# A change to a kernel

A Trainium2 kernel in raw Bass for eight cores. Each change is traced through the code before it is run; then its result is given, and at the end why.

## The inputs

From the reference program:

~~~python
D_MODEL = 1024
BATCH = 16
SEQ = 4096
DEPTH = 1
PLE_DIM = 256
CHUNK = 128
RET_HEADS = 4
RET_V_DIM = D_MODEL // RET_HEADS
RET_QK_DIM = RET_V_DIM // 2
RET_WIDTH = RET_HEADS * RET_V_DIM
SGU_GROUPS = 4
SGU_WIDTH = D_MODEL
SGU_GROUP_DIM = SGU_WIDTH // SGU_GROUPS
ROPE_BASE = 10000.0
NORM_EPS = 1e-6
GN_EPS = 1e-5
IN_SPLITS = (RET_HEADS * RET_QK_DIM, RET_HEADS * RET_QK_DIM, RET_WIDTH, RET_WIDTH,
             SGU_WIDTH, SGU_WIDTH, SGU_WIDTH, D_MODEL, D_MODEL)
IN_WIDTH = sum(IN_SPLITS)
kernel_name = 'hybrid_retention_sgu_block'
def setup_inputs(seed: int = 0) -> dict:
    key = jax.random.key(seed)
    ks = jax.random.split(key, 13)
    f32 = jnp.float32
    nrm = lambda k, shape, scale: jax.random.normal(k, shape, f32) * scale
    return {
        'x': jax.random.normal(ks[0], (BATCH, SEQ, D_MODEL), f32),
        'p': jax.random.normal(ks[1], (DEPTH, BATCH, SEQ, PLE_DIM), f32),
        'w_in': nrm(ks[2], (DEPTH, D_MODEL, IN_WIDTH), D_MODEL ** -0.5),
        'w_ret_out': nrm(ks[3], (DEPTH, RET_WIDTH, D_MODEL), RET_WIDTH ** -0.5),
        'w_sgu_out': nrm(ks[4], (DEPTH, SGU_WIDTH, D_MODEL), SGU_WIDTH ** -0.5),
        'w_out': nrm(ks[5], (DEPTH, D_MODEL, D_MODEL), D_MODEL ** -0.5),
        'sgu_ws': nrm(ks[6], (DEPTH, SGU_GROUPS, CHUNK, CHUNK), CHUNK ** -0.5),
        'sgu_bs': 1.0 + nrm(ks[7], (DEPTH, SGU_GROUPS, CHUNK), 0.01),
        'w_ple_gate': nrm(ks[8], (DEPTH, D_MODEL, D_MODEL), D_MODEL ** -0.5),
        'w_ple_proj': nrm(ks[9], (DEPTH, PLE_DIM, D_MODEL), PLE_DIM ** -0.5),
        'g_mixer': 1.0 + nrm(ks[10], (DEPTH, D_MODEL), 0.05),
        'g_ple': 1.0 + nrm(ks[11], (DEPTH, D_MODEL), 0.05),
        'g_final': 1.0 + nrm(ks[12], (D_MODEL,), 0.05),
    }
~~~

## The kernel

This version passes the check below. Parts that the changes do not touch are left out, as marked.

~~~python
import numpy as np
from contextlib import ExitStack
import concourse.bass as bass
import concourse.mybir as mybir
from concourse.bass_utils import run_bass_kernel_spmd
F32 = mybir.dt.float32
BF16 = mybir.dt.bfloat16
AF = mybir.ActivationFunctionType
ALU = mybir.AluOpType
N_CORES = 8
D = 1024
SEQ = 4096
TOK = 2 * SEQ
ST = 512
NST = TOK // ST
NCH = ST // 128
PLE = 256
NBLK = 24
NRING = 4
NORM_EPS = 1e-6
GN_EPS = 1e-5
OFF_Q, OFF_K, OFF_V, OFF_RG, OFF_SU, OFF_SV, OFF_SG, OFF_MR, OFF_MS = 0, 512, 1024, 2048, 3072, 4096, 5120, 6144, 7168
B_Q, B_K, B_SV, B_SU, B_SG, B_V, B_RG = 0, 1, 2, 4, 6, 8, 10
B_MR0, B_MS0, B_MR1, B_MS1, B_RO1, B_SO1, B_RO0, B_SO0 = 12, 13, 14, 15, 16, 17, 18, 19
B_WO, B_PG = 20, 22
C_DT, C_XI, C_ZF, C_GF, C_GMIX, C_GPLE, C_END = 0, 512, 1024, 1536, 2560, 2568, 2576
W_MASK, W_WST, W_END = 0, 128, 640
MG_PLAN = [(0, 0), (1, 0), (0, 4), (1, 4)]
OR_ORDER = (6, 7, 0, 1, 2, 3)
def v3(ap, a, b):
    return ap.rearrange("p (a b) -> p a b", a=a, b=b)
def psum_groups(nst):
# ... lines 33 to 35 left out
    def take(name):
        nonlocal n
        out.append((name, (0, 5, 6, 7)[n % 4] if ret else n % 8))
        n += 1
# ... lines 40 to 88 left out
        for kind, c in (("d", 0), ("d", 1), ("t", 0), ("d", 2), ("t", 1), ("d", 3), ("t", 2), ("e", 0),
                        ("t", 3), ("e", 1), ("e", 2), ("e", 3)):
# ... lines 91 to 101 left out
def psum_table(nst):
    used = [0] * 8
    table = {}
    for name, k in psum_groups(nst):
        table[name] = (k, used[k])
        used[k] += 1
    return table
def block_last_group(s, b):
    if b < B_SV:
        return ("qk", s, 3, b - B_Q)
    if b < B_SU:
        return ("sv", s, 3, b - B_SV)
    if b < B_SG:
        return ("su", s, 4 * (b - B_SU) + 3)
    if b < B_V:
        return ("sg", s, 4 * (b - B_SG) + 3)
    if b < B_RG:
        return ("v", s, 3, b - B_V)
    if b < B_MR0:
        return ("rg", s, 3, b - B_RG)
    if b < B_RO1:
        return ("mg", s, (b - B_MR0) % 2, 4 * ((b - B_MR0) // 2) + 3)
    if b < B_WO:
        return (("or", "os")[(b - B_RO1) % 2], s, 7 - 4 * ((b - B_RO1) // 2))
    if b < B_PG:
        return ("d", s, 3, b - B_WO)
    return ("eg", s, 3, b - B_PG)
def build_program(decay, nst=NST):
    nc = bass.Bass("TRN2", target_bir_lowering=False)
    x_d = nc.dram_tensor("x", [TOK, D], F32, kind="ExternalInput").ap()
    p_d = nc.dram_tensor("p", [TOK, PLE], F32, kind="ExternalInput").ap()
    wall_d = nc.dram_tensor("wall", [NBLK, 128, 8, 512], F32, kind="ExternalInput").ap()
    wpp_d = nc.dram_tensor("wpp", [128, 2, 1024], F32, kind="ExternalInput").ap()
    cpack_d = nc.dram_tensor("cpack", [128, C_END], F32, kind="ExternalInput").ap()
    wspack_d = nc.dram_tensor("wspack", [128, W_END], F32, kind="ExternalInput").ap()
    cstab_d = nc.dram_tensor("cstab", [8, 128, 3 * 4 * 64], F32, kind="ExternalInput").ap()
    ident_d = nc.dram_tensor("ident", [128, 128], F32, kind="ExternalInput").ap()
    bs2_d = nc.dram_tensor("bs2", [2, 512], F32, kind="ExternalInput").ap()
    out_d = nc.dram_tensor("out", [TOK, D], F32, kind="ExternalOutput").ap()
    wsc_d = nc.dram_tensor("wsc", [NBLK, 128, 8, 512], BF16, kind="Internal").ap()
    with ExitStack() as es:
        E = es.enter_context
        def sb(name, shape, dt):
            return E(nc.sbuf_tensor(name, shape, dt))
        def sem(name):
            return E(nc.semaphore(name))
        def sems(name, n):
            return [sem(f"{name}{i}") for i in range(n)]
        cpk = sb("cpk", [128, C_END], F32)
        ident = sb("identb", [128, 128], BF16)
        wsT = sb("wsT", [128, 512], BF16)
        ones2 = sb("ones2", [2, 128], BF16)
        browr = sb("browr", [2, 4, 512], BF16)
        mh = sb("mh", [128, 8], F32)
        wpp = sb("wppb", [128, 2, 1024], BF16)
        ring = sb("ring", [128, NRING, 8 * 512], BF16)
        Fp = sb("Fp", [128, 4, 1024], F32)
        F2 = sb("F2", [128, 4, 512], F32)
        Xr = sb("Xr", [128, 4, 1024], F32)
        Hp = sb("Hp", [128, 5, 1024], BF16)
        Bp = sb("Bp", [128, 2, 512], BF16)
        sigl = sb("sigl", [128, 8, 512], BF16)
        junk = sb("junk", [128, 1024], BF16)
        hT = sb("hT", [128, 2, 8 * 512], BF16)
        vbuf = sb("vbuf", [128, 4, 1024], BF16)
        gu = sb("gu", [128, 8, 512], BF16)
        qkT = sb("qkT", [128, 8, 512], BF16)
        qxT = sb("qxT", [128, 4, 512], BF16)
# ... lines 170 to 177 left out
        PT = sb("pT", [128, 3, 256], BF16)
        CS = sb("cs", [128, 2, 768], F32)
# ... lines 180 to 187 left out
        bank = [E(nc.psum_tensor(f"bank{i}", [128, 512], F32)) for i in range(8)]
        U = psum_table(nst)
        bank_full = sems("bank_full", 8)
        bank_evac = sems("bank_evac", 8)
        x_in = sems("x_in", 4)
        xr_in = sems("xr_in", 4)
        xr_out = sems("xr_out", 4)
        p_in = sems("p_in", 3)
        cs_in = sems("cs_in", 2)
        ring_in = sems("ring_in", NRING)
        ring_cast = sems("ring_cast", NRING)
        wsc_out = sems("wsc_out", NBLK)
        bs_in, id_in, ws_in, cpk_in, wpp_in = sem("bs_in"), sem("id_in"), sem("ws_in"), sem("cpk_in"), sem("wpp_in")
        const_pool = sem("const_pool")
        const_dve = sem("const_dve")
        a_h, sq_done = sem("a_h"), sem("sq_done")
        ms_done = sem("ms_done")
        a_rstd, d_rstd, e_rstd, sv_rstd, ret_rstd = (sem("a_rstd"), sem("d_rstd"), sem("e_rstd"), sem("sv_rstd"),
                                                     sem("ret_rstd"))
        kz_done, xadd_done, state_zero = sem("kz_done"), sem("xadd_done"), sem("state_zero")
        rope_done, sv_stats, sv_aggr, sv_eps, svn_done = (sem("rope_done"), sem("sv_stats"), sem("sv_aggr"),
                                                          sem("sv_eps"), sem("svn_done"))
        gated, state_done, rt_stats, rt_aggr, ret_eps, rgs_done = (sem("gated"), sem("state_done"), sem("rt_stats"),
                                                                   sem("rt_aggr"), sem("ret_eps"), sem("rgs_done"))
        merged_done, xo_done = sem("merged_done"), sem("xo_done")
        def full(*name):
            k, n = U[name]
            return bank_full[k], n + 1
        def evac(*name):
            k, n = U[name]
            return bank_evac[k], n + 1
        def bankof(*name):
            return bank[U[name][0]]
        def slot_in(s, b):
            k = b % NRING
            if s == 0:
                return ring_cast[k], 16 * (b // NRING + 1)
            return ring_in[k], 16 * ((s - 1) * (NBLK // NRING) + b // NRING + 1)
        def blk(b):
            return v3(ring[:, b % NRING], 8, 512)
        def hTv(s):
            return v3(hT[:, s % 2], 8, 512)
        def sq(kind, s, c):
            first = 4 + 12 * s + (4 if s + 1 < nst else 0)
            return sq_done, {"a": c if s == 0 else 4 + 12 * (s - 1) + c, "d": first + c, "e": first + 4 + c}[kind] + 1
        def cs4(s):
            return CS[:, s % 2].rearrange("p (t c f) -> p t c f", t=3, c=4, f=64)
        def chunk(c):
            return slice(c * 128, (c + 1) * 128)
        def half(hf):
            return slice(hf * 512, (hf + 1) * 512)
        DTm = cpk[:, C_DT:C_XI]
        XIm = v3(cpk[:, C_XI:C_ZF], 4, 128)
        ZFm = cpk[:, C_ZF:C_GF]
        GFm = cpk[:, C_GF:C_GMIX]
        GMIX = cpk[:, C_GMIX:C_GPLE]
        GPLE = cpk[:, C_GPLE:C_END]
        bs2, hi2f, lo2f, hi2 = F2[0:2, 0, :], F2[0:2, 1, :], F2[0:2, 2, :], Bp[0:2, 0, :]
        wsp = Fp[:, 0, :]
        def hp_h(s, c):
            return Hp[:, (20 * s + c) % 5]
        def hp_rot(s, c):
            return Hp[:, (20 * s + 4 + c) % 5]
        def hp_rgs(s, c):
            return Hp[:, (20 * s + 8 + 2 * c) % 5]
        def hp_rn(s, c):
            return Hp[:, (20 * s + 9 + 2 * c) % 5]
        def hp_x1(s, c):
            return Hp[:, (20 * s + 20 + c) % 5]
        block = E(nc.Block())
        @block.tensor
        def _(h):
            def claim(*name):
                k, n = U[name]
                if n > 0:
                    h.wait_ge(bank_evac[k], n)
                return bank[k][:]
            def done(ins, *name):
                ins.then_inc(bank_full[U[name][0]], 1)
            def proj(name, s, c, b):
                hv = hTv(s)
                w = blk(b)
                if c == 0:
                    h.wait_ge(*slot_in(s, b))
                o = claim(*name)
                for kt in range(8):
                    ins = h.matmul(o, lhsT=hv[:, kt, chunk(c)], rhs=w[:, kt, :], start=(kt == 0), stop=(kt == 7))
                done(ins, *name)
            def projT(name, src, b, m):
                w = blk(b)
                o = claim(*name)
                for kt in range(8):
                    ins = h.matmul(o, lhsT=w[:, kt, chunk(m)], rhs=src[:, kt, :], start=(kt == 0), stop=(kt == 7))
                done(ins, *name)
            def transposes(name, src, n):
                pb = claim(*name).bitcast(BF16)
                for k in range(n):
                    ins = h.transpose(out=pb[:, chunk(k)], in_=src[:, chunk(k)], identity=ident[:])
                done(ins, *name)
            def a_tr(s, c):
                h.wait_ge(a_h, 4 * s + c + 1)
                transposes(("at", s, c), hp_h(s, c), 8)
            def ret_s(s, c):
                o = claim("rs", s, c)
                for hd in range(4):
                    ins = h.matmul(o[:, chunk(hd)], lhsT=qkT[:, 4 + hd, chunk(c)], rhs=qkT[:, hd, chunk(c)], start=True, stop=True)
                done(ins, "rs", s, c)
            def ret_a(s, c):
                o = [claim("rr", s, c, 0), claim("rr", s, c, 1)]
                h.wait_ge(*evac("rs", s, c))
                if s % 8 == 0 and c == 0:
                    h.wait_ge(state_zero, 2 * (s // 8) + 2)
# ... lines 300 to 318 left out
            def ret_t(s, c):
                h.wait_ge(*evac("rr", s, c, 1))
                transposes(("rt", s, c), hp_rn(s, c), 8)
            def outp_s(s, dt):
                b = B_SO1 if dt >= 4 else B_SO0
                if dt % 4 == 0:
                    h.wait_ge(*slot_in(s, b))
                projT(("os", s, dt), gu, b, dt % 4)
            def outp_r(s, dt):
                b = B_RO1 if dt >= 4 else B_RO0
                if dt % 4 == 0:
                    h.wait_ge(*slot_in(s, b))
                if dt == 4:
                    for c in range(NCH):
                        h.wait_ge(*evac("rt", s, c))
                projT(("or", s, dt), retT, b, dt % 4)
            def d_st(s, c):
                for hf in range(2):
                    w = blk(B_WO + hf)
                    if c == 0:
                        h.wait_ge(*slot_in(s, B_WO + hf))
                        h.wait_ge(merged_done, 8 * s + 8)
                    o = claim("d", s, c, hf)
                    for kt in range(8):
                        ins = h.matmul(o, lhsT=mergedT[:, kt, chunk(c)], rhs=w[:, kt, :], start=(kt == 0), stop=(kt == 7))
                    done(ins, "d", s, c, hf)
            def d_tr(s, c):
                h.wait_ge(*evac("d", s, c, 0))
                h.wait_ge(*evac("d", s, c, 1))
                transposes(("dt", s, c), hp_x1(s, c), 8)
                i = 4 * s + c
                h.wait_ge(p_in[i % 3], 16 * (i // 3 + 1))
                transposes(("pt", s, c), Pb[:, i % 3], 2)
            def e_st(s, c):
                i = 4 * s + c
                h1 = v3(H1T[:, i % 3], 8, 128)
                pt = v3(PT[:, i % 3], 2, 128)
                h.wait_ge(*evac("dt", s, c))
                h.wait_ge(*evac("pt", s, c))
                for hf in range(2):
                    w = blk(B_PG + hf)
# ... lines 360 to 374 left out
            for s in range(nst):
                nxt = s + 1 < nst
                hv = hTv(s)
                for c in range(NCH):
                    h.wait_ge(*evac("at", s, c))
                    for j in range(2):
                        proj(("qk", s, c, j), s, c, B_Q + j)
# ... lines 382 to 384 left out
                for dt in range(8):
                    if dt % 4 == 0:
                        h.wait_ge(*slot_in(s, B_SU + dt // 4))
                    projT(("su", s, dt), hv, B_SU + dt // 4, dt % 4)
                for dt in range(8):
                    if dt % 4 == 0:
                        h.wait_ge(*slot_in(s, B_SG + dt // 4))
                    projT(("sg", s, dt), hv, B_SG + dt // 4, dt % 4)
                for c in range(NCH):
                    h.wait_ge(rope_done, 4 * s + c + 1)
                    transposes(("qt", s, c), hp_rot(s, c), 8)
                if s == 0:
                    h.wait_ge(const_pool, 2)
                    h.wait_ge(const_dve, 6)
                h.wait_ge(svn_done, 4 * s + 4)
                for dt in range(8):
                    g = dt // 2
                    o = claim("mix", s, dt)
                    h.matmul(o, lhsT=ones2[0:2, :], rhs=browr[0:2, g, :], start=True, stop=False)
                    for c in range(NCH):
                        ins = h.matmul(o[:, chunk(c)], lhsT=vbuf[:, c, chunk(dt)], rhs=wsT[:, chunk(g)], start=False,
                                       stop=(c == NCH - 1))
                    done(ins, "mix", s, dt)
                for c in range(NCH):
                    for hf in range(2):
                        proj(("v", s, c, hf), s, c, B_V + hf)
                for c in range(NCH):
                    for hf in range(2):
                        proj(("rg", s, c, hf), s, c, B_RG + hf)
                for c in range(NCH):
                    h.wait_ge(*evac("qt", s, c))
                    for hf in range(2):
                        h.wait_ge(*evac("v", s, c, hf))
                ret_s(s, 0)
                for c in range(NCH):
# ... lines 420 to 429 left out
                for dt in range(8):
                    h.wait_ge(*evac("mix", s, dt))
                outp_s(s, 4)
                outp_s(s, 5)
# ... lines 434 to 458 left out
        def _(h):
            squares = [0]
            def square(src, st):
                if squares[0] > 0:
                    h.wait_ge(sq_done, squares[0])
                h.activation(out=junk[:], in_=src, func=AF.Square, accum_out=st[:, 0:1]).then_inc(sq_done, 1)
                squares[0] += 1
            def a_sq(s, c):
                h.wait_ge(x_in[c], 16 * (s + 1))
                square(Fp[:, c], st_a[:, c])
            def a_cp(s, c):
                h.wait_ge(a_rstd, 4 * s + c + 1)
                if s > 0:
                    h.wait_ge(*full("rt", s - 1, 3))
                h.activation(out=hp_h(s, c), in_=Fp[:, c], func=AF.Copy, scale=st_a[:, c, 1:2]).then_inc(a_h, 1)
            def est(s, c):
                h.wait_ge(d_rstd, 4 * s + c + 1)
                for hf in range(2):
                    h.wait_ge(*full("eg", s, c, hf))
                    i = 2 * (4 * s + c) + hf
                    if i >= 4:
                        h.wait_ge(xadd_done, i - 3)
                    k, _ = U[("eg", s, c, hf)]
                    h.activation(out=F2[:, i % 4], in_=bank[k][:], func=AF.Sigmoid, scale=st_d[:, c, 1:2]).then_inc(bank_evac[k], 1)
            def est_tail(s, c):
                i = 4 * s + c
                h.wait_ge(xadd_done, 2 * i + 2)
                square(Xr[:, c], st_e[:, c])
            def evict(name, out, func):
                k, _ = U[name]
                h.wait_ge(*full(*name))
                h.activation(out=out, in_=bank[k][:], func=func).then_inc(bank_evac[k], 1)
            def ret_t(s, c):
                k, _ = U[("rt", s, c)]
                h.wait_ge(*full("rt", s, c))
                h.activation(out=retT[:, :, chunk(c)], in_=v3(bank[k][:].bitcast(BF16), 8, 128), func=AF.Copy).then_inc(bank_evac[k], 1)
            for c in range(NCH):
                a_sq(0, c)
            for c in range(NCH):
                a_cp(0, c)
            for s in range(nst):
# ... lines 500 to 508 left out
                for dt in range(8):
                    if dt >= 2:
                        h.wait_ge(gated, 8 * s + dt - 1)
                    elif s > 0:
                        h.wait_ge(*full("rr", s - 1, 3, 1))
                    evict(("sg", s, dt), Bp[:, dt % 2], AF.Silu)
                h.wait_ge(*full("mix", s, 7))
                for c in range(NCH):
                    for hf in range(2):
# ... lines 518 to 539 left out
                def d_sq(c):
                    h.wait_ge(*evac("d", s, c, 0))
                    h.wait_ge(*evac("d", s, c, 1))
                    square(Xr[:, c], st_d[:, c])
                for c in range(NCH):
# ... lines 545 to 554 left out
        def _(h):
            def a_tr(s, c):
                k, _ = U[("at", s, c)]
                h.wait_ge(*full("at", s, c))
                if s >= 2 and c == 0:
                    h.wait_ge(*full("mg", s - 2, 1, 7))
                h.tensor_tensor(out=hTv(s)[:, :, chunk(c)], in0=v3(bank[k][:].bitcast(BF16), 8, 128),
                                in1=GMIX.unsqueeze(2).to_broadcast([128, 8, 128]), op=ALU.mult).then_inc(bank_evac[k], 1)
            def qk(s, c):
                t4 = cs4(s)
# ... lines 565 to 574 left out
                for j in range(2):
                    k, _ = U[("qk", s, c, j)]
                    xv = bank[k][:].rearrange("p (h t f) -> p h t f", h=4, t=2, f=64)
                    hs = slice(4 * j, 4 * j + 4)
                    h.wait_ge(*full("qk", s, c, j))
                    h.tensor_tensor(out=tav[:, hs], in0=xv, in1=cosb, op=ALU.mult)
                    h.tensor_tensor(out=tbv[:, hs, 0, :], in0=xv[:, :, 1, :], in1=nsin, op=ALU.mult)
                    h.tensor_tensor(out=tbv[:, hs, 1, :], in0=xv[:, :, 0, :], in1=psin, op=ALU.mult).then_inc(bank_evac[k], 1)
                h.wait_ge(*evac("qk", s, c, 0))
                h.wait_ge(*evac("qk", s, c, 1))
                h.tensor_tensor(out=hp_rot(s, c), in0=Fp[:, (2 * c) % 4], in1=Fp[:, (2 * c + 1) % 4], op=ALU.add).then_inc(rope_done, 1)
            def qk_tr(s, c):
                k, _ = U[("qt", s, c)]
                tp = v3(bank[k][:].bitcast(BF16), 8, 128)
                h.wait_ge(*full("qt", s, c))
                h.tensor_copy(out=qkT[:, :, chunk(c)], in_=tp)
                h.tensor_tensor(out=qxT[:, :, chunk(c)], in0=tp[:, 0:4, :], in1=XIm, op=ALU.mult).then_inc(bank_evac[k], 1)
            def sv(s, c):
                i = 4 * s + c
                for hf in range(2):
                    h.wait_ge(*evac("sv", s, c, hf))
                    h.bn_stats(out=sv12[:, c, hf * 6:(hf + 1) * 6], in_=Fp[:, c, half(hf)]).then_inc(sv_stats, 1)
                h.wait_ge(sv_stats, 2 * i + 2)
                h.bn_aggr(out=st_sv[:, c, 0:2], in_=sv12[:, c, :].rearrange("p (a b) -> p a b", a=2, b=6)).then_inc(sv_aggr, 1)
                h.wait_ge(sv_aggr, i + 1)
                h.tensor_scalar(out=st_sv[:, c, 2:3], in0=st_sv[:, c, 1:2], scalar1=GN_EPS, scalar2=None, op0=ALU.add).then_inc(sv_eps, 1)
                h.wait_ge(sv_rstd, i + 1)
                if s > 0 and c == 0:
                    h.wait_ge(*full("rk", s - 1, 3, 1))
                h.tensor_scalar(out=vbuf[:, c, :], in0=Fp[:, c], scalar1=st_sv[:, c, 0:1], scalar2=st_sv[:, c, 3:4],
                                op0=ALU.subtract, op1=ALU.mult).then_inc(svn_done, 1)
            def sg(s, dt):
                h.wait_ge(*evac("su", s, dt))
                h.wait_ge(*evac("sg", s, dt))
                h.tensor_tensor(out=gu[:, dt, :], in0=gu[:, dt, :], in1=Bp[:, dt % 2], op=ALU.mult).then_inc(gated, 1)
            def mix(s, dt):
                k, _ = U[("mix", s, dt)]
                h.wait_ge(gated, 8 * s + dt + 1)
                h.wait_ge(*full("mix", s, dt))
                h.tensor_tensor(out=gu[:, dt, :], in0=bank[k][:], in1=gu[:, dt, :], op=ALU.mult).then_inc(bank_evac[k], 1)
            def ret_s(s, c):
                k, _ = U[("rs", s, c)]
                h.wait_ge(*full("rs", s, c))
                if c >= 2:
                    h.wait_ge(*full("rr", s, c - 2, 1))
                h.tensor_tensor(out=Bp[:, c % 2], in0=bank[k][:], in1=DTm, op=ALU.mult).then_inc(bank_evac[k], 1)
            def ret_a(s, c):
                i = 4 * s + c
                kr = [U[("rr", s, c, 0)][0], U[("rr", s, c, 1)][0]]
                kk = [U[("rk", s, c, 0)][0], U[("rk", s, c, 1)][0]]
                par = c % 2
                if s % 8 == 0 and c == 0:
                    h.wait_ge(state_zero, 2 * (s // 8) + 2)
                for hd in range(4):
# ... lines 629 to 631 left out
                    ins = h.scalar_tensor_tensor(out=state32[:, hs], in0=state32[:, hs], scalar=float(decay[hd]),
                                                 in1=bank[kk[hd // 2]][:, (hd % 2) * 256:(hd % 2 + 1) * 256], op0=ALU.mult, op1=ALU.add)
                    if hd % 2:
                        ins.then_inc(bank_evac[kk[hd // 2]], 1)
                h.wait_ge(*evac("rk", s, c, 0))
                h.wait_ge(*evac("rk", s, c, 1))
                h.tensor_copy(out=state_bf[:], in_=state32[:]).then_inc(state_done, 1)
                src = [bank[kr[hd // 2]][:, (hd % 2) * 256:(hd % 2 + 1) * 256] for hd in range(4)]
                for hd in range(4):
                    ins = h.bn_stats(out=rt24[:, par, hd * 6:(hd + 1) * 6], in_=src[hd])
                ins.then_inc(rt_stats, 1)
                h.wait_ge(rt_stats, i + 1)
                for hd in range(4):
                    ins = h.bn_aggr(out=st_mv[:, c, 2 * hd:2 * hd + 2], in_=rt24[:, par, hd * 6:(hd + 1) * 6].unsqueeze(1))
                ins.then_inc(rt_aggr, 1)
                mv2 = st_mv[:, c].rearrange("p (h t) -> p h t", h=4, t=2)
                h.wait_ge(rt_aggr, i + 1)
                h.tensor_scalar(out=st_rs[:, c, 0:4], in0=mv2[:, :, 1], scalar1=GN_EPS, scalar2=None, op0=ALU.add).then_inc(ret_eps, 1)
                h.wait_ge(*evac("rg", s, c, 1))
                h.wait_ge(ret_rstd, i + 1)
                for hd in range(4):
                    hs = slice(hd * 256, (hd + 1) * 256)
                    ins = h.tensor_scalar(out=hp_rgs(s, c)[:, hs], in0=rg[:, c, hs], scalar1=st_rs[:, c, 4 + hd:5 + hd], scalar2=None,
                                          op0=ALU.mult)
                ins.then_inc(rgs_done, 1)
                h.wait_ge(rgs_done, i + 1)
                for hd in range(4):
                    hs = slice(hd * 256, (hd + 1) * 256)
                    ins = h.scalar_tensor_tensor(out=hp_rn(s, c)[:, hs], in0=src[hd], scalar=st_mv[:, c, 2 * hd:2 * hd + 1],
                                                 in1=hp_rgs(s, c)[:, hs], op0=ALU.subtract, op1=ALU.mult)
                    if hd % 2:
                        ins.then_inc(bank_evac[kr[hd // 2]], 1)
            f2 = {}
            order = [("b", 4), ("b", 5), ("b", 6), ("a", 4), ("a", 5), ("a", 6)]
            for dt in OR_ORDER[1:]:
                order += [("b", dt), ("a", dt)]
            merged_at = {dt: i + 1 for i, dt in enumerate((4, 5) + OR_ORDER)}
            for i, key in enumerate(order):
                f2[key] = i % 4, merged_at[order[i - 4][1]] if i >= 4 else 0
            def f2_slot(s, kind, dt):
                i, merged = f2[(kind, dt)]
                if merged:
                    h.wait_ge(merged_done, 8 * s + merged)
                elif s > 0:
                    h.wait_ge(xadd_done, 8 * s)
                return F2[:, i]
            def os_(s, dt):
                k, _ = U[("os", s, dt)]
                sig = sigl[:, 4 + dt, :] if dt < 4 else mergedT[:, dt, :]
                h.wait_ge(*evac("mg", s, 1, dt))
                h.wait_ge(*full("os", s, dt))
                h.tensor_tensor(out=f2_slot(s, "b", dt), in0=bank[k][:], in1=sig, op=ALU.mult).then_inc(bank_evac[k], 1)
            def or_(s, i, dt):
                k, _ = U[("or", s, dt)]
                sig = sigl[:, dt, :] if dt < 4 else mergedT[:, dt - 4, :]
                a_, b_ = f2_slot(s, "a", dt), F2[:, f2[("b", dt)][0]]
                h.wait_ge(*evac("mg", s, 0, dt))
                h.wait_ge(*full("or", s, dt))
                h.tensor_tensor(out=a_, in0=bank[k][:], in1=sig, op=ALU.mult).then_inc(bank_evac[k], 1)
                h.wait_ge(*evac("or", s, dt))
                h.tensor_tensor(out=mergedT[:, dt, :], in0=a_, in1=b_, op=ALU.add).then_inc(merged_done, 1)
            def dst(s, c):
                h.wait_ge(xr_in[c], 16 * (s + 1))
                for hf in range(2):
                    k, _ = U[("d", s, c, hf)]
                    h.wait_ge(*full("d", s, c, hf))
                    h.tensor_tensor(out=hp_x1(s, c)[:, half(hf)], in0=bank[k][:], in1=Xr[:, c, half(hf)], op=ALU.add)
                    h.tensor_tensor(out=Xr[:, c, half(hf)], in0=bank[k][:], in1=Xr[:, c, half(hf)], op=ALU.add).then_inc(bank_evac[k], 1)
            def d_tr(s, c):
                i = 4 * s + c
                k, _ = U[("dt", s, c)]
                h.wait_ge(*full("dt", s, c))
                if i >= 3:
                    h.wait_ge(*full("ep", (i - 3) // 4, (i - 3) % 4, 1))
                h.tensor_tensor(out=v3(H1T[:, i % 3], 8, 128), in0=v3(bank[k][:].bitcast(BF16), 8, 128),
                                in1=GPLE.unsqueeze(2).to_broadcast([128, 8, 128]), op=ALU.mult).then_inc(bank_evac[k], 1)
                k, _ = U[("pt", s, c)]
                h.wait_ge(*full("pt", s, c))
                h.tensor_copy(out=v3(PT[:, i % 3], 2, 128), in_=v3(bank[k][:].bitcast(BF16)[:, 0:256], 2, 128)).then_inc(bank_evac[k], 1)
            def est(s, c):
                for hf in range(2):
                    i = 2 * (4 * s + c) + hf
                    k, _ = U[("ep", s, c, hf)]
                    h.wait_ge(*evac("eg", s, c, hf))
                    h.wait_ge(*full("ep", s, c, hf))
                    h.tensor_tensor(out=F2[:, i % 4], in0=bank[k][:], in1=F2[:, i % 4], op=ALU.mult).then_inc(bank_evac[k], 1)
            def est_tail(s, c):
                i = 4 * s + c
                h.wait_ge(e_rstd, i + 1)
                h.scalar_tensor_tensor(out=Xr[:, c], in0=Xr[:, c], scalar=st_e[:, c, 1:2], in1=GFm, op0=ALU.mult, op1=ALU.mult).then_inc(xo_done, 1)
            h.wait_ge(ws_in, 16)
            h.tensor_tensor(out=v3(wsT[:], 4, 128), in0=v3(wsp[:, W_WST:W_END], 4, 128),
                            in1=wsp[:, W_MASK:W_WST].unsqueeze(1).to_broadcast([128, 4, 128]), op=ALU.mult).then_inc(const_dve, 1)
            h.wait_ge(bs_in, 16)
            h.tensor_copy(out=hi2, in_=bs2).then_inc(const_dve, 1)
            h.wait_ge(const_dve, 2)
            h.tensor_copy(out=hi2f, in_=hi2).then_inc(const_dve, 1)
            h.wait_ge(const_dve, 3)
            h.tensor_tensor(out=lo2f, in0=bs2, in1=hi2f, op=ALU.subtract).then_inc(const_dve, 1)
            br4 = browr[:].rearrange("p g (r i) -> p g r i", r=4, i=128)
            h.wait_ge(const_dve, 4)
            h.tensor_copy(out=br4, in_=v3(lo2f, 4, 128).unsqueeze(2).to_broadcast([2, 4, 4, 128])).then_inc(const_dve, 1)
            h.wait_ge(const_dve, 5)
            h.tensor_copy(out=br4[0:1], in_=v3(hi2[0:1, :], 4, 128).unsqueeze(2).to_broadcast([1, 4, 4, 128])).then_inc(const_dve, 1)
            h.wait_ge(cpk_in, 16)
            for c in range(NCH):
                a_tr(0, c)
            for s in range(nst):
                nxt = s + 1 < nst
                for c in range(NCH):
                    qk(s, c)
                for c in range(NCH):
                    sv(s, c)
                for dt in range(8):
                    sg(s, dt)
                for c in range(NCH):
                    qk_tr(s, c)
                for dt in range(8):
                    mix(s, dt)
                ret_s(s, 0)
                for c in range(NCH):
# ... lines 753 to 785 left out
        def _(h):
            steps = [0]
            def rstd(st, kind, s, c, out_sem):
                h.wait_ge(*sq(kind, s, c))
                h.tensor_scalar(out=st[:, 1:2], in0=st[:, 0:1], scalar1=1.0 / D, scalar2=NORM_EPS, op0=ALU.mult,
                                op1=ALU.add).then_inc(ms_done, 1)
                steps[0] += 1
                h.wait_ge(ms_done, steps[0])
                h.tensor_tensor(out=st[:, 1:2], in0=st[:, 1:2], in1=mh[:, 0:1], op=ALU.pow).then_inc(out_sem, 1)
            def cast_load(b):
                k = b % NRING
                if b >= NRING:
                    h.wait_ge(*full(*block_last_group(0, b - NRING)))
                    h.wait_ge(wsc_out[b - NRING], 16)
                h.dma_start(out=v3(ring[:, k], 8, 512), in_=wall_d[b, :, :, :]).then_inc(ring_cast[k], 16)
            loads = [0]
            def release(s, n):
                if s == 0:
                    for _ in range(n):
                        if loads[0] < NBLK:
                            cast_load(loads[0])
                            loads[0] += 1
            def load_p(s, c):
                i = 4 * s + c
                if i >= 3:
                    h.wait_ge(*full("pt", (i - 3) // 4, (i - 3) % 4))
                h.dma_start(out=Pb[:, i % 3], in_=p_d[128 * i:128 * (i + 1), :]).then_inc(p_in[i % 3], 16)
            def est(s, c):
                for hf in range(2):
                    i = 2 * (4 * s + c) + hf
                    h.wait_ge(*evac("ep", s, c, hf))
                    h.tensor_tensor(out=Xr[:, c, half(hf)], in0=Xr[:, c, half(hf)], in1=F2[:, i % 4], op=ALU.add).then_inc(xadd_done, 1)
            def est_tail(s, c):
                i = 4 * s + c
                rstd(st_e[:, c], "e", s, c, e_rstd)
                h.wait_ge(xo_done, i + 1)
                h.dma_start(out=out_d[128 * i:128 * (i + 1), :], in_=Xr[:, c]).then_inc(xr_out[c], 16)
            h.dma_start(out=ident[:], in_=ident_d[:, :]).then_inc(id_in, 16)
            h.memset(ones2[:], 1.0).then_inc(const_pool, 1)
            h.memset(mh[:], -0.5).then_inc(const_pool, 1)
            release(0, NRING)
            h.dma_start(out=wpp[:], in_=wpp_d[:, :, :]).then_inc(wpp_in, 16)
            h.wait_ge(const_pool, 2)
            for c in range(NCH):
                rstd(st_a[:, c], "a", 0, c, a_rstd)
            h.wait_ge(cpk_in, 16)
            for s in range(nst):
                nxt = s + 1 < nst
                if s > 0:
                    h.wait_ge(*full("rk", s - 1, 3, 1))
                for c in range(NCH):
                    h.wait_ge(rope_done, 4 * s + c + 1)
                    h.tensor_tensor(out=kz[:, c, :], in0=hp_rot(s, c)[:, 512:1024], in1=ZFm, op=ALU.mult).then_inc(kz_done, 1)
                release(s, 2)
                for c in range(NCH):
                    i = 4 * s + c
                    h.wait_ge(sv_eps, i + 1)
                    h.tensor_tensor(out=st_sv[:, c, 3:4], in0=st_sv[:, c, 2:3], in1=mh[:, 0:1], op=ALU.pow).then_inc(sv_rstd, 1)
                release(s, 10)
                if s % 8 == 0:
                    if s > 0:
                        h.wait_ge(state_done, 4 * s)
                        h.wait_ge(*full("rr", s - 1, 3, 1))
                    h.memset(state32[:], 0.0).then_inc(state_zero, 1)
                    h.memset(state_bf[:], 0.0).then_inc(state_zero, 1)
                for c in range(NCH):
                    i = 4 * s + c
                    h.wait_ge(ret_eps, i + 1)
                    h.tensor_tensor(out=st_rs[:, c, 4:8], in0=st_rs[:, c, 0:4], in1=mh[:, 0:4], op=ALU.pow).then_inc(ret_rstd, 1)
                    release(s, 1)
                for c in range(3):
                    load_p(s, c)
                if nxt:
                    for c in range(NCH):
                        rstd(st_a[:, c], "a", s + 1, c, a_rstd)
                release(s, 4)
                for c in range(NCH):
                    rstd(st_d[:, c], "d", s, c, d_rstd)
# ... lines 864 to 876 left out
        def _(h):
            def load_x(s, c):
                if c == 0:
                    if s >= 2:
                        h.wait_ge(rope_done, 4 * (s - 1))
                    h.dma_start(out=CS[:, s % 2], in_=cstab_d[s % 8, :, :]).then_inc(cs_in[s % 2], 16)
                i = 4 * s + c
                if s > 0:
                    h.wait_ge(svn_done, 4 * (s - 1) + c + 1)
                elif c == 0:
                    h.wait_ge(const_dve, 1)
                h.dma_start(out=Fp[:, c], in_=x_d[128 * i:128 * (i + 1), :]).then_inc(x_in[c], 16)
            def load_xr(s, c):
                i = 4 * s + c
                if s > 0:
                    h.wait_ge(xr_out[c], 16 * s)
                h.dma_start(out=Xr[:, c], in_=x_d[128 * i:128 * (i + 1), :]).then_inc(xr_in[c], 16)
            loads = [0]
            def release(n):
                for _ in range(n):
                    i = loads[0]
                    if i >= nst * NBLK:
                        return
                    loads[0] += 1
                    s, b = i // NBLK, i % NBLK
                    k = b % NRING
                    if s == 0:
                        h.wait_ge(ring_cast[k], 16 * (b // NRING + 1))
                        h.dma_start(out=wsc_d[b, :, :, :], in_=v3(ring[:, k], 8, 512)).then_inc(wsc_out[b], 16)
                    else:
                        if s == 1:
                            h.wait_ge(wsc_out[b], 16)
                            h.wait_ge(wsc_out[(b - NRING) % NBLK], 16)
                        j = i - NRING
                        h.wait_ge(*full(*block_last_group(j // NBLK, j % NBLK)))
                        h.dma_start(out=v3(ring[:, k], 8, 512), in_=wsc_d[b, :, :, :]).then_inc(ring_in[k], 16)
            h.dma_start(out=bs2, in_=bs2_d[:, :]).then_inc(bs_in, 16)
            h.dma_start(out=wsp[:, 0:W_END], in_=wspack_d[:, :]).then_inc(ws_in, 16)
            for c in range(NCH):
                load_x(0, c)
            h.dma_start(out=cpk[:], in_=cpack_d[:, :]).then_inc(cpk_in, 16)
            release(NRING)
            for s in range(nst):
                release(12)
                if s + 1 < nst:
                    for c in range(NCH):
                        load_x(s + 1, c)
                release(4)
                for c in range(NCH):
                    load_xr(s, c)
                release(8)
            for c in range(NCH):
                h.wait_ge(xr_out[c], 16 * nst)
        build_program.sbuf_left = nc.sbuf_bytes_remaining
    return nc
def _module_constants():
# ... lines 933 to 939 left out
    DT = np.ascontiguousarray((dec * scale).transpose(2, 0, 1)).reshape(128, 512).astype(f32)
    zeta = np.exp((127.0 - idx)[:, None] * log_g[None, :])
    xi = np.exp((idx + 1.0)[:, None] * log_g[None, :]) * scale
    XI = np.broadcast_to(xi.T.reshape(1, 512), (128, 512)).astype(f32)
    ZF = np.repeat(zeta, 128, axis=1).astype(f32)
    decay = np.exp(128.0 * log_g).astype(f32)
    maskT = (idx[None, :] >= idx[:, None]).astype(f32)
    half = 64
    inv = np.power(10000.0, -(np.arange(half, dtype=f64) / half))
    ang = np.arange(SEQ, dtype=f64)[:, None] * inv[None, :]
    cos = np.cos(ang)
    sin = np.sin(ang)
    tab = np.stack([cos, sin, -sin], 0).reshape(3, 8, 4, 128, half)
    cstab = np.ascontiguousarray(tab.transpose(1, 3, 0, 2, 4)).reshape(8, 128, 3 * 4 * half).astype(f32)
    return DT, XI, ZF, decay, maskT, cstab
def _blockify(w, col0):
    return np.ascontiguousarray(w[:, col0:col0 + 512].reshape(8, 128, 512).transpose(1, 0, 2))
_CACHE = {}
_NST = NST
def kernel(x, p, w_in, w_ret_out, w_sgu_out, w_out, sgu_ws, sgu_bs, w_ple_gate, w_ple_proj, g_mixer, g_ple, g_final):
# ... lines 960 to 968 left out
    ws = np.asarray(sgu_ws, dtype=f32)[0]
    bs = np.asarray(sgu_bs, dtype=f32)[0]
    gm = np.asarray(g_mixer, dtype=f32)[0]
    gp = np.asarray(g_ple, dtype=f32)[0]
# ... lines 973 to 979 left out
    for i, (w, c0) in enumerate(order):
        wall[i] = _blockify(w, c0)
    wpp = np.ascontiguousarray(w_pp.reshape(2, 128, 1024).transpose(1, 0, 2))
    cpack = np.empty((128, C_END), dtype=f32)
    cpack[:, C_DT:C_XI] = DT
    cpack[:, C_XI:C_ZF] = XI
    cpack[:, C_ZF:C_GF] = ZF
    cpack[:, C_GF:C_GMIX] = np.broadcast_to(gf[None, :], (128, D))
    wspack = np.empty((128, W_END), dtype=f32)
    wspack[:, W_MASK:W_WST] = maskT
    wspack[:, W_WST:W_END] = ws.transpose(2, 0, 1).reshape(128, 512)
    cpack[:, C_GMIX:C_GPLE] = gm.reshape(8, 128).T
    cpack[:, C_GPLE:C_END] = gp.reshape(8, 128).T
    bs2 = np.ascontiguousarray(np.broadcast_to(bs.reshape(1, 512), (2, 512))).astype(f32)
    ident = np.eye(128, dtype=f32)
    key = ("prog", _NST)
    if key not in _CACHE:
        _CACHE[key] = build_program(decay, nst=_NST)
    nc = _CACHE[key]
    xs = x.reshape(N_CORES, TOK, D)
    ps = p.reshape(N_CORES, TOK, PLE)
    in_maps = []
    for i in range(N_CORES):
        in_maps.append({"x": xs[i], "p": ps[i], "wall": wall, "wpp": wpp, "cpack": cpack, "wspack": wspack, "cstab": cstab,
                        "ident": ident, "bs2": bs2})
    res = run_bass_kernel_spmd(nc, in_maps, core_ids=list(range(N_CORES)))
    out = np.stack([np.asarray(r["out"], dtype=f32) for r in res.results], 0)
    return out.reshape(16, SEQ, D)
~~~

## The check

Each version is built for the chip and then run in the instruction-level simulator with its race detector on. The run must end, and the outputs must be finite and agree with the reference within bounds. A version can fail by a data race, a semaphore race, a deadlock, NaN or inf, wrong values, a read of memory that it has not written, or a refusal by the build. The simulator fills memory that was never written with NaN and refuses most reads of bytes that still belong to an earlier tile.

## Change 1, to the kernel above

~~~diff
--- before.py
+++ after.py
@@ -136,7 +136,7 @@
     wspack_d = nc.dram_tensor("wspack", [128, W_END], F32, kind="ExternalInput").ap()
     cstab_d = nc.dram_tensor("cstab", [8, 128, 3 * 4 * 64], F32, kind="ExternalInput").ap()
     ident_d = nc.dram_tensor("ident", [128, 128], F32, kind="ExternalInput").ap()
-    bs2_d = nc.dram_tensor("bs2", [2, 512], F32, kind="ExternalInput").ap()
+    bsb_d = nc.dram_tensor("bsb", [128, 512], F32, kind="ExternalInput").ap()
     out_d = nc.dram_tensor("out", [TOK, D], F32, kind="ExternalOutput").ap()
     wsc_d = nc.dram_tensor("wsc", [NBLK, 128, 8, 512], BF16, kind="Internal").ap()
     with ExitStack() as es:
@@ -150,8 +150,7 @@
         cpk = sb("cpk", [128, C_END], F32)
         ident = sb("identb", [128, 128], BF16)
         wsT = sb("wsT", [128, 512], BF16)
-        ones2 = sb("ones2", [2, 128], BF16)
-        browr = sb("browr", [2, 4, 512], BF16)
+        browb = sb("browb", [128, 4, 128], F32)
         mh = sb("mh", [128, 8], F32)
         wpp = sb("wppb", [128, 2, 1024], BF16)
         ring = sb("ring", [128, NRING, 8 * 512], BF16)
@@ -200,6 +199,7 @@
         bs_in, id_in, ws_in, cpk_in, wpp_in = sem("bs_in"), sem("id_in"), sem("ws_in"), sem("cpk_in"), sem("wpp_in")
         const_pool = sem("const_pool")
         const_dve = sem("const_dve")
+        biased, mixed = sem("biased"), sem("mixed")
         a_h, sq_done = sem("a_h"), sem("sq_done")
         ms_done = sem("ms_done")
         a_rstd, d_rstd, e_rstd, sv_rstd, ret_rstd = (sem("a_rstd"), sem("d_rstd"), sem("e_rstd"), sem("sv_rstd"),
@@ -242,7 +242,6 @@
         GFm = cpk[:, C_GF:C_GMIX]
         GMIX = cpk[:, C_GMIX:C_GPLE]
         GPLE = cpk[:, C_GPLE:C_END]
-        bs2, hi2f, lo2f, hi2 = F2[0:2, 0, :], F2[0:2, 1, :], F2[0:2, 2, :], Bp[0:2, 0, :]
         wsp = Fp[:, 0, :]
         def hp_h(s, c):
             return Hp[:, (20 * s + c) % 5]
@@ -394,16 +393,13 @@
                     h.wait_ge(rope_done, 4 * s + c + 1)
                     transposes(("qt", s, c), hp_rot(s, c), 8)
                 if s == 0:
-                    h.wait_ge(const_pool, 2)
-                    h.wait_ge(const_dve, 6)
+                    h.wait_ge(const_dve, 1)
                 h.wait_ge(svn_done, 4 * s + 4)
                 for dt in range(8):
-                    g = dt // 2
                     o = claim("mix", s, dt)
-                    h.matmul(o, lhsT=ones2[0:2, :], rhs=browr[0:2, g, :], start=True, stop=False)
                     for c in range(NCH):
-                        ins = h.matmul(o[:, chunk(c)], lhsT=vbuf[:, c, chunk(dt)], rhs=wsT[:, chunk(g)], start=False,
-                                       stop=(c == NCH - 1))
+                        ins = h.matmul(o[:, chunk(c)], lhsT=vbuf[:, c, chunk(dt)], rhs=wsT[:, chunk(dt // 2)], start=True,
+                                       stop=True)
                     done(ins, "mix", s, dt)
                 for c in range(NCH):
                     for hf in range(2):
@@ -611,7 +607,10 @@
                 k, _ = U[("mix", s, dt)]
                 h.wait_ge(gated, 8 * s + dt + 1)
                 h.wait_ge(*full("mix", s, dt))
-                h.tensor_tensor(out=gu[:, dt, :], in0=bank[k][:], in1=gu[:, dt, :], op=ALU.mult).then_inc(bank_evac[k], 1)
+                h.tensor_tensor(out=bank[k][:], in0=bank[k][:], in1=gu[:, dt, :], op=ALU.mult).then_inc(mixed, 1)
+                h.wait_ge(mixed, 8 * s + dt + 1)
+                h.wait_ge(biased, 8 * s + dt + 1)
+                h.tensor_tensor(out=gu[:, dt, :], in0=bank[k][:], in1=F2[:, dt % 4], op=ALU.add).then_inc(bank_evac[k], 1)
             def ret_s(s, c):
                 k, _ = U[("rs", s, c)]
                 h.wait_ge(*full("rs", s, c))
@@ -672,8 +671,8 @@
                 i, merged = f2[(kind, dt)]
                 if merged:
                     h.wait_ge(merged_done, 8 * s + merged)
-                elif s > 0:
-                    h.wait_ge(xadd_done, 8 * s)
+                else:
+                    h.wait_ge(*evac("mix", s, 4 + i))
                 return F2[:, i]
             def os_(s, dt):
                 k, _ = U[("os", s, dt)]
@@ -722,17 +721,6 @@
             h.wait_ge(ws_in, 16)
             h.tensor_tensor(out=v3(wsT[:], 4, 128), in0=v3(wsp[:, W_WST:W_END], 4, 128),
                             in1=wsp[:, W_MASK:W_WST].unsqueeze(1).to_broadcast([128, 4, 128]), op=ALU.mult).then_inc(const_dve, 1)
-            h.wait_ge(bs_in, 16)
-            h.tensor_copy(out=hi2, in_=bs2).then_inc(const_dve, 1)
-            h.wait_ge(const_dve, 2)
-            h.tensor_copy(out=hi2f, in_=hi2).then_inc(const_dve, 1)
-            h.wait_ge(const_dve, 3)
-            h.tensor_tensor(out=lo2f, in0=bs2, in1=hi2f, op=ALU.subtract).then_inc(const_dve, 1)
-            br4 = browr[:].rearrange("p g (r i) -> p g r i", r=4, i=128)
-            h.wait_ge(const_dve, 4)
-            h.tensor_copy(out=br4, in_=v3(lo2f, 4, 128).unsqueeze(2).to_broadcast([2, 4, 4, 128])).then_inc(const_dve, 1)
-            h.wait_ge(const_dve, 5)
-            h.tensor_copy(out=br4[0:1], in_=v3(hi2[0:1, :], 4, 128).unsqueeze(2).to_broadcast([1, 4, 4, 128])).then_inc(const_dve, 1)
             h.wait_ge(cpk_in, 16)
             for c in range(NCH):
                 a_tr(0, c)
@@ -821,11 +809,10 @@
                 h.wait_ge(xo_done, i + 1)
                 h.dma_start(out=out_d[128 * i:128 * (i + 1), :], in_=Xr[:, c]).then_inc(xr_out[c], 16)
             h.dma_start(out=ident[:], in_=ident_d[:, :]).then_inc(id_in, 16)
-            h.memset(ones2[:], 1.0).then_inc(const_pool, 1)
             h.memset(mh[:], -0.5).then_inc(const_pool, 1)
             release(0, NRING)
             h.dma_start(out=wpp[:], in_=wpp_d[:, :, :]).then_inc(wpp_in, 16)
-            h.wait_ge(const_pool, 2)
+            h.wait_ge(const_pool, 1)
             for c in range(NCH):
                 rstd(st_a[:, c], "a", 0, c, a_rstd)
             h.wait_ge(cpk_in, 16)
@@ -841,7 +828,16 @@
                     i = 4 * s + c
                     h.wait_ge(sv_eps, i + 1)
                     h.tensor_tensor(out=st_sv[:, c, 3:4], in0=st_sv[:, c, 2:3], in1=mh[:, 0:1], op=ALU.pow).then_inc(sv_rstd, 1)
-                release(s, 10)
+                release(s, 4)
+                if s == 0:
+                    h.wait_ge(bs_in, 16)
+                for dt in range(8):
+                    h.wait_ge(gated, 8 * s + dt + 1)
+                    if dt >= 4:
+                        h.wait_ge(*evac("mix", s, dt - 4))
+                    h.tensor_tensor(out=v3(F2[:, dt % 4], NCH, 128), in0=v3(gu[:, dt, :], NCH, 128),
+                                    in1=browb[:, dt // 2].unsqueeze(1).to_broadcast([128, NCH, 128]), op=ALU.mult).then_inc(biased, 1)
+                release(s, 6)
                 if s % 8 == 0:
                     if s > 0:
                         h.wait_ge(state_done, 4 * s)
@@ -910,7 +906,7 @@
                         j = i - NRING
                         h.wait_ge(*full(*block_last_group(j // NBLK, j % NBLK)))
                         h.dma_start(out=v3(ring[:, k], 8, 512), in_=wsc_d[b, :, :, :]).then_inc(ring_in[k], 16)
-            h.dma_start(out=bs2, in_=bs2_d[:, :]).then_inc(bs_in, 16)
+            h.dma_start(out=browb[:].rearrange("p g i -> p (g i)"), in_=bsb_d[:, :]).then_inc(bs_in, 16)
             h.dma_start(out=wsp[:, 0:W_END], in_=wspack_d[:, :]).then_inc(ws_in, 16)
             for c in range(NCH):
                 load_x(0, c)
@@ -990,7 +986,7 @@
     wspack[:, W_WST:W_END] = ws.transpose(2, 0, 1).reshape(128, 512)
     cpack[:, C_GMIX:C_GPLE] = gm.reshape(8, 128).T
     cpack[:, C_GPLE:C_END] = gp.reshape(8, 128).T
-    bs2 = np.ascontiguousarray(np.broadcast_to(bs.reshape(1, 512), (2, 512))).astype(f32)
+    bsb = np.ascontiguousarray(np.broadcast_to(bs.reshape(1, 512), (128, 512))).astype(f32)
     ident = np.eye(128, dtype=f32)
     key = ("prog", _NST)
     if key not in _CACHE:
@@ -1001,7 +997,7 @@
     in_maps = []
     for i in range(N_CORES):
         in_maps.append({"x": xs[i], "p": ps[i], "wall": wall, "wpp": wpp, "cpack": cpack, "wspack": wspack, "cstab": cstab,
-                        "ident": ident, "bs2": bs2})
+                        "ident": ident, "bsb": bsb})
     res = run_bass_kernel_spmd(nc, in_maps, core_ids=list(range(N_CORES)))
     out = np.stack([np.asarray(r["out"], dtype=f32) for r in res.results], 0)
     return out.reshape(16, SEQ, D)
~~~

### Trace

1. The diff, in order.
 - DRAM input `bs2` [2, 512] becomes `bsb` [128, 512].
 - `ones2` and `browr` go; `browb` [128, 4, 128] F32 arrives.
 - Semaphores `biased` and `mixed` arrive.
 - The aliases `bs2, hi2f, lo2f, hi2` over F2 and Bp go.
 - PE: the bias matmul goes; four matmuls per mix bank with `start=True, stop=True`; the waits become `const_dve` 1.
 - DVE `mix`: multiply in place in PSUM, then add F2 into gu.
 - `f2_slot`: the `xadd_done` wait becomes a mix-evac wait.
 - DVE prologue: five const operations and the `bs_in` wait go.
 - Pool: the `ones2` memset goes, `const_pool` 1; a bias loop of eight products sits between `release(s, 4)` and `release(s, 6)`.
 - SP loads `browb`; the host builds and passes `bsb`.

2. Names and space. `browr` took 4096 bytes per partition and `ones2` 256; `browb` takes 4·128·4 = 2048, so SBUF use falls. The two new semaphores join roughly a hundred declared ones, under the 256 on the core, of which some are reserved. The destination of the DMA flattens to [128, 512] F32, the shape of `bsb_d`. The map key `"bsb"` matches the declared name.

3. Is the arithmetic the same? Before, gu·(mix + bias), with the bias of group g = dt//2 varying along the 128 positions of a chunk and repeated four times. Now Pool computes gu·browb with `browb[:, dt // 2].unsqueeze(1).to_broadcast([128, NCH, 128])`, the same value at chunk c, position i. The host's `bs.reshape(1, 512)` is group-major, matching `p (g i)`. DVE forms mix·gu + gu·bias in fp32. The expansion is exact algebra.

4. Four `start=True` matmuls in one bank: does one destroy another's columns? Under the Trainium skill's PSUM page, a first matmul clears written-bits over the bank but not data, and overwrites its own columns. Each of the four groups is a single matmul, so nothing accumulates afterwards. Columns 0–127, 128–255, 256–383 and 384–511 cover the bank. Only the last carries `done`, and matmuls complete in program order, so `full` covers all four.

5. DVE writing the bank in place. `out=bank[k][:]` is F32, a four-byte dtype that VectorE may write. Each instruction has one PSUM input; gu and F2 lie in SBUF. The second reads what the first wrote, and DVE order alone does not make that safe; `h.wait_ge(mixed, 8 * s + dt + 1)` sits between them. The count is one per dt: at s=0, dt=0 it is 1; at s=1, dt=3 it is 12; at s=15, dt=7 it is 128. `bank_evac` now hangs on the second instruction, still one increment per mix, so PE's `claim` cannot reuse the bank before the add has finished.

6. Does Pool read gu while it changes? Pool waits `gated, 8 * s + dt + 1`, the increment of DVE's `sg` for that dt. The next writer of gu[:, dt] is the add in `mix`, which waits `biased, 8 * s + dt + 1`, incremented by that very Pool product. The first DVE multiply only reads gu. Read and write are ordered both ways.

7. F2 inside one supertile. Pool writes slot dt % 4. For dt=4 it waits `evac("mix", s, 0)`, the DVE add that read slot 0; for dt=7, `evac("mix", s, 3)`. DVE reads slot dt % 4 after `biased`. The operands are all SBUF, legal for Pool: gu bf16, browb F32, out F32.

8. F2 from the previous supertile: dt < 4 has no explicit wait. At s=0 nobody else has used F2, since the bs2 staging is gone. At s=1 the slots were last used by `est(0, ·)`: ACT's sigmoid, DVE's multiply, and Pool's add into Xr, which waits `evac("ep", ...)`. The call site on Pool is in left-out lines, but the printed start of the loop contains no `est`, so the calls for s fall at the end of trip s. The read itself: `est_tail` on Pool runs `rstd(st_e...)`, waiting for the "e" square; ACT issues that after `xadd_done` 2·i+2. For i=3 that is 8, all adds done. So Pool has waited past its own last F2 reads before the next bias product.

9. The removed `xadd_done` wait in `f2_slot`. The first four keys are (b,4), (b,5), (b,6), (a,4) in slots 0 to 3, and now wait `evac("mix", s, 4 + i)`. Mix dt = 4+i is the last reader of slot i. That DVE add itself waited for `biased`, which follows Pool's `est` of s−1 by step 8. So the old ordering is still reached, through Pool. Later keys keep their `merged_done` waits, and `merged_at` is never below 1, so the else branch is taken only for i < 4.

10. ACT's `est` writes F2 with `xadd_done, i - 3` for i ≥ 4, and no such wait for i < 4 at s=0. It first waits `d_rstd`, which follows the d square, the d evac, and PE's `merged_done, 8 * s + 8`. All DVE reads of F2 for os/or and mix precede that.

11. Deadlock at s=0, where Pool also feeds the ring. Loaded: 4 at the start, 2 after kz, then 4, making blocks 0–9. `gated` needs su (4, 5) and sg (6, 7), all present. Block 9 waits for the last su group of block 5, which PE issues before sg. Mix needs no block. So Pool's waits on `gated` and `evac("mix", 0, 0..3)` can be met before block 10 loads; PE needs blocks 10 and 11 only at rg, after mix and after v (8, 9). `release(0, 6)` then brings 10–15, restoring the former total of 10. SP's `release(12)` waits for casts through block 15, as they come.

12. The other cycle: DVE `mix` waits for Pool's `biased`, and Pool's dt=4 product waits for mix 0. Products 0–3 need only `gated`, so mix 0 proceeds, freeing product 4, and so on to 7. Pool's earlier waits (rope, `sv_eps`) come from DVE's qk and sv, before sg. ACT's wait on `full("mix", s, 7)` depends on PE, which waits for DVE's `rope_done` and `svn_done`, both raised before `sg`, plus evacs that keep moving. For s > 0 no loads stand in Pool's path. The state memsets and `ret_rstd` follow the loop, and DVE wants them only after mix. No cycle closes.

13. Removed waits. `bs_in` moves to Pool at s=0, before the first read of browb, a buffer no other engine reads. `const_dve` 1 still covers wsT, its sole remaining increment; the printed SP wait also asks for 1. `const_pool` now has one increment, mh, and Pool waits for 1. Whether a left-out line asks for the former counts or names ones2 cannot be seen.

14. Semaphore uniqueness. `biased` is raised only by Pool in dt order, `mixed` only by DVE, `bs_in` by one DMA. No wait can be met by a different increment.

15. Weighing: no fault was found. The riskiest new access is Pool's write into F2 for dt < 4 at s > 0; the "e" square wait in `est_tail` closes it, with `evac("ep", ...)` behind it. What remains is the call order in left-out lines and the flattening rearrange in the builder. The forecast is that this version passes.

Verdict before the run: it passes the check (chance of passing: 87 in 100).

### Result

The version passed the check. It also gave the right result on a Trainium2 chip.

## Why change 1 passed

A near version deadlocked:

~~~text
DeadlockException: Deadlock detected!
simulate(): machine quiescent with 5 timeline(s) still parked — deadlock:
  Core 0: DVE waits for ACT, ACT waits for PE, PE waits for PL, PL waits for DVE.
  Core 0: DVE is stuck at I-23797 (EventSemaphore, just before kernel.py:605): bank_evac4 (Sem112) is 3 and must be >= 4. ACT I-20323 (Activation, kernel.py:486) would add 1, but comes 1 instruction after I-20322, where ACT is stuck; 252 more instructions would add to it.
[cut]
~~~

From that version to this one:

~~~diff
--- before.py
+++ after.py
@@ -829,4 +829,5 @@
                     h.wait_ge(sv_eps, i + 1)
                     h.tensor_tensor(out=st_sv[:, c, 3:4], in0=st_sv[:, c, 2:3], in1=mh[:, 0:1], op=ALU.pow).then_inc(sv_rstd, 1)
+                release(s, 4)
                 if s == 0:
                     h.wait_ge(bs_in, 16)
@@ -837,5 +838,5 @@
                     h.tensor_tensor(out=v3(F2[:, dt % 4], NCH, 128), in0=v3(gu[:, dt, :], NCH, 128),
                                     in1=browb[:, dt // 2].unsqueeze(1).to_broadcast([128, NCH, 128]), op=ALU.mult).then_inc(biased, 1)
-                release(s, 10)
+                release(s, 6)
                 if s % 8 == 0:
                     if s > 0:
~~~

The easiest place to break is ring feeding in the first supertile. Pool now waits `gated, 8 * s + dt + 1`, and Pool also issues the casts that fill the ring.

Before its bias loop, Pool has issued `release(0, NRING)` and `release(s, 2)`, that is blocks 0 to 5. The `sg` matmuls need blocks 6 and 7 (`B_SG` is 6). `release(s, 4)` before the loop issues blocks 6 to 9, so PE can run `sg`, ACT can evict it, and DVE can raise `gated`. The highest of these, block 9, waits on `su` group 7, which PE issues before `sg`, and on SP's store of block 5, which needs only a cast already issued, so the added release closes no cycle.

The near version had only `release(s, 10)`, after the loop. Pool then waited for DVE's `gated`, DVE for ACT's eviction, ACT for PE's `sg` bank, and PE for block 6 from Pool. That is the message's cycle, "DVE waits for ACT, ACT waits for PE, PE waits for PL, PL waits for DVE". The message does not name the group of the DVE wait on `bank_evac4`, but by the diff's line numbers line 605 is the multiply in DVE's `sg`. Its two waits are for `su` and `sg` evictions, and `su` needs only blocks 4 and 5, already issued, so the stuck wait is `evac("sg", s, dt)`. Pool works through its instructions in program order, so a load behind a wait cannot feed that wait.

The trace in hindsight. The forecast was right. Step 11 decided it: it counts blocks 0–9 as issued before Pool's wait on `gated`, which covers blocks 6 and 7, and it restores the former total with 10–15. The near version's run confirms this is where a cycle could form. Step 8 rests partly on left-out lines for where `est` is called on Pool. Step 13 left open the former `const_pool` and `const_dve` counts, and step 15 the flattening rearrange; the simulator pass settles both there, and the right chip result agrees.

To carry over. When an engine that also issues weight loads gains a wait on another engine's result, list by number the blocks it has issued before that wait, and check that they include every block the awaited result needs.
